# A change to a kernel

A Trainium2 kernel in raw Bass. Each change is traced through the code before it is run; then its result is given, and at the end why.

## The inputs

From the reference program:

~~~python
D_MODEL = 2048
BATCH = 1
SEQ = 256
DEPTH = 2
CHUNK = 64
N_MIXERS = 2
N_GDN_LAYERS = (DEPTH + 1) // 2
N_S5_LAYERS = DEPTH // 2
GDN_K_HEADS = 16
GDN_V_HEADS = 32
GDN_HEAD_K = 128
GDN_HEAD_V = 128
GDN_CONV = 4
GDN_KEY_DIM = GDN_K_HEADS * GDN_HEAD_K
GDN_VAL_DIM = GDN_V_HEADS * GDN_HEAD_V
GDN_CONV_DIM = 2 * GDN_KEY_DIM + GDN_VAL_DIM
GDN_PROJ_DIM = GDN_CONV_DIM + GDN_VAL_DIM + 2 * GDN_V_HEADS
S5_GROUP_CH = 16
S5_GROUPS = D_MODEL // S5_GROUP_CH
S5_STATE = 64
FF_DIM = 4 * D_MODEL
PLE_DIM = 256
NORM_EPS = 1e-6
L2_EPS = 1e-6
kernel_name = 'hybrid_gdn_s5_stream_encoder'
~~~

The reference program's inputs, by name, type and shape:

~~~text
x: float32 [1, 256, 2048]
p: float32 [2, 1, 256, 256]
norm_mix: float32 [2, 2048]
norm_mlp: float32 [2, 2048]
norm_ple: float32 [2, 2048]
norm_final: float32 [2048]
gdn_w_in: float32 [1, 2048, 12352]
gdn_conv_w: float32 [1, 4, 8192]
gdn_a_log: float32 [1, 32]
gdn_dt_bias: float32 [1, 32]
gdn_o_norm: float32 [1, 128]
gdn_w_out: float32 [1, 4096, 2048]
s5_w_in: float32 [1, 2048, 2048]
s5_lam_re: float32 [1, 128, 64]
s5_lam_im: float32 [1, 128, 64]
s5_log_step: float32 [1, 128]
s5_b_re: float32 [1, 128, 64, 16]
s5_b_im: float32 [1, 128, 64, 16]
s5_c_re: float32 [1, 128, 16, 64]
s5_c_im: float32 [1, 128, 16, 64]
s5_d: float32 [1, 2048]
s5_w_out: float32 [1, 2048, 4096]
mlp_w_up: float32 [2, 2048, 8192]
mlp_w_down: float32 [2, 8192, 2048]
ple_w_proj: float32 [2, 256, 2048]
ple_w_gate: float32 [2, 2048, 2048]
~~~

## The kernel

This version passes the check below. Parts that the changes do not touch are left out, as marked.

~~~python
import math
from contextlib import ExitStack
import concourse.bass as bass
from concourse import mybir
ALU = mybir.AluOpType
ACT = mybir.ActivationFunctionType
F32 = mybir.dt.float32
F32R = mybir.dt.float32r
def span(x, n):
    return slice(x, x + n) if isinstance(x, int) else bass.ds(x, n)
P = 128
NT = 256
D = 2048
KT = D // P
FF = 4 * D
KH = 16
QUARTERS = 4
QK = KT // QUARTERS
EPS = 1e-6
MAGIC = 12582912.0
C_ID, C_ONE, C_U, C_SAME, C_M16, C_L1, C_L2, C_HALF, C_T, C_PAR = 0, 128, 256, 384, 512, 640, 768, 896, 1152, 1408
C_EPS = 1414
V_MIX, V_MLP, V_PLE, V_FIN, V_D = 0, 32, 64, 96, 112
H_BETA, H_NGC, H_BHALF, H_BEXP, H_KD, H_COLS = 0, 4, 8, 12, 14, 16
GDN_CHUNKS = 6 * KH
LAM_PARAMS, N_PARAMS, SIDE_PARAMS = 4, 6, 10
UNITS = 32
TWO_PI_EXACT = 2 * math.pi
TWO_PI = 6.283185
PI_BELOW = 3.1415925
TP1, TP2 = 6.28125, 2029 / 2 ** 20
TP3 = 2 * math.pi - TP1 - TP2
class Sems:
    def __init__(self, nc, ctx):
        self._nc, self._ctx, self._made = nc, ctx, {}
    def __call__(self, name):
        if name not in self._made:
            self._made[name] = self._ctx.enter_context(self._nc.semaphore(name))
        return self._made[name]
def trunk(nc, t, out):
    with ExitStack() as ctx:
        S = Sems(nc, ctx)
        def sb(name, shape, dt=F32, scope=ctx):
            return scope.enter_context(nc.sbuf_tensor(name, shape, dt))
        bank = [ctx.enter_context(nc.psum_tensor(f"bank{i}", [P, 512], F32)) for i in range(8)]
# ... lines 46 to 89 left out
        def gs(name, shape, dt=F32):
            return sb(name, shape, dt, g1)
# ... lines 92 to 107 left out
        T = [gs(f"T{i}", [P, 4, P]) for i in range(4)]
# ... lines 109 to 117 left out
        def ls(name, shape, dt=F32):
            return sb(name, shape, dt, g2)
# ... lines 120 to 158 left out
        h_dram = nc.dram_tensor("h_scratch", (P, KT, NT), F32, kind="Internal").ap()
        gc_dram = nc.dram_tensor("gc_scratch", (2, KH, 2 * P), F32, kind="Internal").ap()
        b_dram = nc.dram_tensor("b_scratch", (UNITS, P, 512), F32, kind="Internal").ap()
        c_dram = nc.dram_tensor("c_scratch", (UNITS, P, 4, P), F32, kind="Internal").ap()
        r_dram = nc.dram_tensor("r_scratch", (UNITS, P, 2, P), F32, kind="Internal").ap()
        k_dram = nc.dram_tensor("k_scratch", (UNITS * 64, 224), F32, kind="Internal").ap()
        u_dram = nc.dram_tensor("u_scratch", (KT, P, NT), F32, kind="Internal").ap()
# ... lines 166 to 173 left out
        w_s5o_d = t["s5_w_out"][0].rearrange("(kt p) n -> p kt n", p=P)
        plan, n0, t0 = {}, GDN_CHUNKS, GDN_CHUNKS
        shapes = [("gout", 8, 4, 2)]
        for l in range(2):
# ... lines 178 to 182 left out
        for name, rounds, chunks, tiles in shapes:
            plan[name] = (n0, t0, rounds, chunks, tiles)
            n0 += rounds * chunks
            t0 += rounds * tiles
        N_CHUNKS = n0
        def landed_before(n):
            if n < GDN_CHUNKS:
                return n // 3 + 1
            m = n - GDN_CHUNKS
            return m // 4 + 1 + (GDN_CHUNKS // 3 if m % 4 < 3 else 0)
        def raw_slot(n):
            return n % 3 if n < GDN_CHUNKS else (n - GDN_CHUNKS) % 4
        def gc_rows(r):
            at = gc_dram[:, r, :] if isinstance(r, int) else gc_dram[:, span(r, 1), :].rearrange("b o q -> b (o q)")
            return at.unsqueeze(0).to_broadcast([P, 2, 2 * P])
        def load(sp, slot, src, split_done):
            if split_done is not None:
                sp.wait_ge(S("lo_ready"), split_done)
            sp.dma_start(raw[slot][:, :].rearrange("p (k n) -> p k n", k=KT), src).then_inc(S(f"raw_landed{slot}"), 16)
        def split_hi(eng, n, q, slot, landed, reused=True, par=None, later=0):
            if q == 0:
                eng.wait_ge(S(f"raw_landed{slot}"), 16 * landed)
            if reused:
                eng.wait_ge(S("weights_used"), 4 * n - 7 + q + later)
            c = slice(q * QK * P, (q + 1) * QK * P)
            eng.activation(w_hi[par][:, c], raw[slot][:, c], ACT.Copy).then_inc(S("hi_ready"), 1)
        def split_lo(eng, n, q, slot, par):
            eng.wait_ge(S("hi_ready"), 4 * n + q + 1)
            c = slice(q * QK * P, (q + 1) * QK * P)
            eng.tensor_tensor(w_lo[par][:, c], raw[slot][:, c], w_hi[par][:, c].bitcast(F32),
                              ALU.subtract).then_inc(S("lo_ready"), 1)
        def multiply(eng, n, q, par, tpar, rhs, k0=0, kend=KT, tile_free=None, last=False):
            if tile_free is not None:
                eng.wait_ge(S("acc_freed"), tile_free)
            eng.wait_ge(S("lo_ready"), 4 * n + q + 1)
            a = acc[tpar]
            for i in range(QK):
                kt = q * QK + i
                w = slice(kt * P, (kt + 1) * P)
                eng.matmul(a[:, :], w_hi[par][:, w], rhs[:, k0 + kt, :], start=(k0 + kt == 0), stop=False)
                mm = eng.matmul(a[:, 0:NT], w_lo[par][:, w], rhs[:, k0 + kt, 0:NT], start=False,
                                stop=(k0 + kt == kend - 1))
            mm.then_inc(S("weights_used"), 1)
        def half_copy(eng, n_end, tau, par, first=False, later=0):
            eng.wait_ge(S("weights_used"), 4 * n_end + later)
            if not first:
                eng.wait_ge(S("acc_freed"), tau - 1)
            eng.activation(half[:, par, :], acc[par][:, NT:2 * NT], ACT.Copy).then_inc(S("half_copied"), 1)
        def sum_halves(eng, tau, par, dst):
            eng.wait_ge(S("half_copied"), tau + 1)
            eng.tensor_tensor(dst, acc[par][:, 0:NT], half[:, par, :], ALU.add).then_inc(S("acc_freed"), 1)
        def norm_feed_scalar(eng, k, tile, gain, updated):
            eng.wait_ge(S("h_updated"), updated)
            first = isinstance(tile, int) and tile == 0
            eng.wait_ge(S("sq_summed"), tile + (KT * k + (2 if first else 1)))
            eng.activation(sqb[:, 0 if first else 1, :], h[:, span(tile, 1), :], ACT.Square).then_inc(S("squared"), 1)
            if gain is not None:
                norm_hi(eng, tile, gain)
        def norm_hi(eng, tile, gain):
            eng.activation(act[:, span(tile, 1), 0:NT], h[:, span(tile, 1), :], ACT.Copy,
                           scale=vec[:, span(tile + gain, 1)]).then_inc(S("norm_hi"), 1)
        def norm_lo(eng, k, tile, gain):
            eng.wait_ge(S("norm_hi"), tile + (KT * k + 1))
            eng.scalar_tensor_tensor(act[:, span(tile, 1), NT:2 * NT], h[:, span(tile, 1), :], vec[:, span(tile + gain, 1)],
                                     act[:, span(tile, 1), 0:NT].bitcast(F32), ALU.mult, ALU.subtract).then_inc(S("act_ready"), 1)
        def norm_add(eng, k, tile):
            if isinstance(tile, int) and tile == 0:
                return
            eng.wait_ge(S("squared"), tile + (KT * k + 1))
            eng.wait_ge(S("sq_summed"), tile + (KT * k + 1))
            eng.tensor_tensor(sqb[:, 0, :], sqb[:, 0, :], sqb[:, 1, :], ALU.add).then_inc(S("sq_summed"), 1)
        def norm_sum(eng, k):
            eng.wait_ge(S("sq_summed"), KT * (k + 1) + 1)
            eng.matmul(F[:, 0:NT], ones, sqb[:, 0, :], start=True, stop=True).then_inc(S("sq_summed"), 1)
        def norm_root(eng, k):
            eng.wait_ge(S("sq_summed"), 2 + KT * (k + 1))
            eng.activation(rms[:, :], F[:, 0:NT], ACT.Sqrt, scale=1.0 / D, bias=eps[:, 0:1]).then_inc(S("rms_root"), 1)
        def norm_scale(eng, k):
            eng.wait_ge(S("rms_root"), k + 1)
            eng.reciprocal(rms[:, :], rms[:, :]).then_inc(S("rms_ready"), 1)
            eng.wait_ge(S("rms_ready"), k + 1)
        def s5_rounds(eng, tile):
            for j in range(4):
                tile(0, j)
            with eng.Fori(1, 3) as i:
                for j in range(4):
                    tile(i, j)
            for j in range(4):
                tile(3, j)
        def ahead(i, j, d):
            return not isinstance(i, int) or 0 <= 4 * i + j + d < KT
        norm_of, h_done, upd = {}, {}, 0
# ... lines 275 to 282 left out
        K_FINAL, H_FINAL = k, upd
# ... lines 284 to 292 left out
        def idx(x, n=1):
            return slice(x, x + n) if isinstance(x, int) else bass.ds(x, n)
        def one_of(d, v):
            return d[v] if isinstance(v, int) else d[bass.ds(v, 1)][0]
        def s5_weights(eng, m):
            n0 = plan["s5in"][0]
            if m < KT:
                src = w_s5i_d[:, :, m * P:(m + 1) * P]
            else:
                j = m - KT
                src = w_s5o_d[:, :, (j % 2) * D + (j // 2) * P:(j % 2) * D + (j // 2 + 1) * P]
            load(eng, m % 4, src, 4 * (n0 + m) - 12)
        block = ctx.enter_context(nc.Block())
        @block.sync
        def _(sp):
# ... lines 308 to 328 left out
                col = 8192 + 256 * (KH - 1) + P * c
                load(sp, n % 3, w_in_d[:, :, col:col + P], 4 * (n - 2))
            def gout_src(i, j):
                return w_gout_d[j % 2][:, :, span(i * 256 + (j // 2) * P, P)] if not isinstance(i, int) else \
                    w_gout_d[j % 2][:, :, (2 * i + j // 2) * P:(2 * i + j // 2 + 1) * P]
            for j in range(4):
                n = GDN_CHUNKS + j
                if j == 3:
                    sp.wait_ge(S("mid_lo"), 1 + KH)
                    sp.wait_ge(S("h_saved"), 16)
                    sp.dma_start(h[:, :, :], h_dram).then_inc(S("h_loaded"), 16)
                load(sp, j, gout_src(0, j), 4 * (n - 2))
            def s5_parameters(v):
                if not isinstance(v, int) or v:
                    sp.wait_ge(S("spread"), v)
                for ri, nm in enumerate(("re", "im")):
                    sp.dma_start(b_in[:, ri, :, :], one_of(t[f"s5_b_{nm}"][0].rearrange(
                        "(c r g) p e -> c (g p) r e", g=2, r=2), v)).then_inc(S("bc_in"), 16)
                    sp.dma_start(c_in[0:64, ri, :], one_of(t[f"s5_c_{nm}"][0].rearrange(
                        "(c g) e p -> c (g e) p", g=4), v)).then_inc(S("bc_in"), 16)
                sp.dma_start(d_in[0:64, 0:1], one_of(t["s5_d"][0].rearrange("(c p o) -> c p o", p=64, o=1), v),
                             allow_slow_non_contiguous=True).then_inc(S("bc_in"), 16)
            def store_u(ct, j):
                sp.wait_ge(S("u_ready"), ct + 1)
                sp.dma_start(one_of(u_dram, ct), u[:, j % 2, :, :].rearrange("p t c -> p (t c)")).then_inc(S("u_saved"), 16)
            def load_uf(ct, j):
                if not isinstance(ct, int) or ct >= 4:
                    sp.wait_ge(S("y_done"), ct - 3)
                sp.wait_ge(S("u_saved"), ct * 16 + 16)
                src = one_of(u_dram, ct).rearrange("(a g) (t c) -> t g a c", g=32, t=4)
                for back in range(4):
                    sp.dma_start(uf[32 * back:32 * back + 32, j % 4, :, :], src[3 - back]).then_inc(S(f"u_in{j % 4}"), 16)
            def s5_tile(i, j):
                ct = i * 4 + j
                if ahead(i, j, 2):
                    store_u(ct + 2, j)
                    load_uf(ct + 2, j + 2)
            def sub_loads(name, i, j):
                n0 = plan[name][0]
                col = lambda step, off: span(i * step + off, P) if not isinstance(i, int) else slice(i * step + off, i * step + off + P)
                if name == "gout":
                    src = gout_src(i, j)
                elif name[:2] == "up":
                    src = w_up_d[int(name[2])][:, :, col(512, int(name[3]) * 4096 + j * P)]
                elif name[:4] == "down":
                    src = w_down_d[int(name[4])][2 * int(name[5]) + j % 2][:, :, col(256, (j // 2) * P)]
                elif name[:3] == "ple":
                    l = int(name[3])
                    src = w_gate_d[l][:, :, col(512, j * P)]
                elif name == "s5in":
                    src = w_s5i_d[:, :, col(512, j * P)]
                else:
                    src = w_s5o_d[:, :, col(256, (j % 2) * D + (j // 2) * P)]
                load(sp, j, src, i * 16 + (4 * (n0 + j) - (12 if name != "gout" else 8)))
                if name[:3] == "ple":
                    if l or not isinstance(i, int) or j >= 2:
                        sp.wait_ge(S("projected"), i * 4 + (16 * l + j - 1))
                    sp.dma_start(wp[:, j % 2, :, :], w_pp_d[l][:, :, col(512, j * P)]).then_inc(S(f"wp_in{j % 2}"), 16)
                if name in unit_of and j == 2:
                    s5_parameters(i + unit_of[name])
            for name, (n0, t0, rounds, chunks, tiles) in plan.items():
                first = 0
                if name == "ple0":
                    first = 1
                    for j in range(4):
                        sub_loads(name, 0, j)
                        if j == 1:
                            sp.wait_ge(S("C_ready"), UNITS)
                            sp.dma_start(pn[:, :, :], t["p"][0][0].rearrange("(b p) e -> p b e", p=P)).then_inc(S("p_in"), 16)
                if name == "s5in":
                    for j in range(4):
                        sub_loads(name, 0, j)
                    sp.wait_ge(S("b_saved"), 32 * UNITS)
                    sp.wait_ge(S("c_saved"), 16 * UNITS)
                    sp.wait_ge(S("k_saved"), 16 * UNITS)
                    for m in (4, 5):
                        s5_weights(sp, m)
                    for ct in range(2):
                        store_u(ct, ct)
                        load_uf(ct, ct)
                    s5_rounds(sp, s5_tile)
                    continue
                if name in ("gout", "s5out"):
                    first = 1
                with sp.Fori(first, rounds) as i:
                    for j in range(4):
                        sub_loads(name, i, j)
                if name == "s5out":
                    sp.wait_ge(S("s5_lo"), 1 + KT)
                    sp.dma_start(pn[:, :, :], t["p"][1][0].rearrange("(b p) e -> p b e", p=P)).then_inc(S("p_in"), 16)
            for i in range(8):
                sp.wait_ge(S("row_ready"), i + 1)
                sp.dma_start(out[0].rearrange("(b p) d -> b p d", p=P)[i % 2][:, (i // 2) * 512:(i // 2 + 1) * 512],
                             row_out[i]).then_inc(S(f"stored{i % 2}"), 16)
            for a in range(2):
                sp.wait_ge(S(f"stored{a}"), 64)
        @block.tensor
        def _(pe):
            for name in ("sq_summed", "sq_summed"):
                pe.sem_inc(S(name), 1)
            def turn_x(src, again):
                for g in range(8):
                    bk = (C, Dk, E, F)[g % 4]
                    if g >= 4:
                        pe.wait_ge(*((S("h0_ready"), g - 3) if again else (S("act_ready0"), 2 * (g - 4) + 2)))
                    for a in range(2):
                        for b in range(2):
                            mm = pe.transpose(bk[:, a * NT + b * P:a * NT + (b + 1) * P],
                                              src[:, b, (2 * g + a) * P:(2 * g + a + 1) * P], ident)
                    mm.then_inc(S("x_turned"), 1)
# ... lines 439 to 457 left out
            def ba_turn():
                pe.wait_ge(S("ba_out"), 2)
                for b in range(2):
                    for half_ in range(2):
                        mm = pe.matmul(A[:, b * 64:(b + 1) * 64], ba_out[:, half_ * NT + b * P:half_ * NT + (b + 1) * P],
                                       cf[:, 15, :], start=(half_ == 0), stop=(half_ == 1))
                mm.then_inc(S("ba_done"), 1)
            def squared_lengths(r):
                pe.wait_ge(S("sq_ready"), r + 1)
                pe.matmul(Dk[:, :], ones, sq[:, :, :].rearrange("p m q -> p (m q)"), start=True, stop=True).then_inc(S("ssum"), 1)
            def key_products(r):
                pe.wait_ge(S("qkn_ready"), r + 1)
                for b in range(2):
                    mm = pe.matmul(F[:, b * P:(b + 1) * P], kq[:, 1, b, :], kq[:, 1, b, :], start=True, stop=True)
                mm.then_inc(S("kk_done"), 1)
# ... lines 473 to 493 left out
            def four(bk, lhs, rhs, name, turn_=False):
                for m in range(4):
                    if turn_:
                        mm = pe.transpose(bk[:, m * P:(m + 1) * P], lhs[:, m, :], ident)
                    else:
                        mm = pe.matmul(bk[:, m * P:(m + 1) * P], lhs[:, m, :], rhs[:, m, :], start=True, stop=True)
                mm.then_inc(S(name), 1)
# ... lines 501 to 611 left out
            def head(r, last):
                for s in range(24):
                    if s < 8 or not last:
                        c, q = s // 4, s % 4
                        n = 6 * r + 4 + c
                        multiply(pe, n, q, c % 2, c % 2, act, tile_free=n - 1 if q == 0 else None)
                    if s == 16 and not last:
                        squared_lengths(r + 1)
                    core(r, s)
                    if s == 21 and not last:
                        key_products(r + 1)
# ... lines 623 to 625 left out
            def turn_p(l):
                pe.wait_ge(S("p_in"), 16 * (l + 1))
                for e in range(2):
                    for b in range(2):
                        mm = pe.transpose(E[:, e * NT + b * P:e * NT + (b + 1) * P], pn[:, b, e * P:(e + 1) * P], ident)
                mm.then_inc(S("p_turned"), 1)
            def turn_c(v):
                pe.wait_ge(S("c_spread"), v + 1)
                if not isinstance(v, int) or v:
                    pe.wait_ge(S("c_copied"), v)
                for e in range(2):
                    mm = pe.transpose(A[:, e * P:(e + 1) * P], c_blk[:, e, :, :].rearrange("p g q -> p (g q)"), ident)
                mm.then_inc(S("c_turned"), 1)
# ... lines 639 to 655 left out
            def state_inputs(ct, i, j):
                pe.wait_ge(S(f"u_in{j}"), i * 64 + 64)
                pe.wait_ge(S(f"b_in{j % 2}"), i * 32 + 16 * (j // 2 + 1))
                if ahead(i, j, -2):
                    pe.wait_ge(S("rotated_in"), ct - 1)
                for a in range(4):
                    for ri in range(2):
                        mm = pe.matmul((A, B)[j % 2][:, (2 * a + ri) * 64:(2 * a + ri + 1) * 64], m_b[:, j % 2, a, ri, :],
                                       uf[:, j, a, :], start=True, stop=True)
                mm.then_inc(S("v_done"), 1)
            def outputs(ct, i, j):
                pe.wait_ge(S(f"c_in{j % 2}"), i * 160 + 80 * (j // 2 + 1))
                pe.wait_ge(S("x_ready"), ct + 1)
                if not isinstance(ct, int) or ct >= 2:
                    pe.wait_ge(S("z_ready"), ct - 1)
                for a in range(4):
                    dst = (C, Dk)[j % 2][:, a * 64:(a + 1) * 64]
                    later = (C, Dk)[j % 2][:, a * 64 + 1:(a + 1) * 64]
                    pe.matmul(dst, m_t[:, j % 2, a, :], uf[:, j, a, :], start=True, stop=False)
                    pe.matmul(later, m_c[:, j % 2, a, 0, :], x[:, j % 2, 0, a, 0:63], start=False, stop=False)
                    mm = pe.matmul(later, m_c[:, j % 2, a, 1, :], x[:, j % 2, 1, a, 0:63], start=False, stop=True)
                mm.then_inc(S("y_done"), 1)
            def by_channel(ct, j):
                pe.wait_ge(S("z_ready"), ct + 1)
                if not isinstance(ct, int) or ct >= 2:
                    pe.wait_ge(S("s5_lo"), ct)
                for t_ in range(4):
                    for a in range(4):
                        mm = pe.matmul((E, F)[j % 2][32 * a:32 * a + 32, t_ * 64:(t_ + 1) * 64], ident[:, 32 * t_:32 * t_ + 32],
                                       z5[:, j % 2, a * 64:(a + 1) * 64], start=True, stop=True)
                mm.then_inc(S("z_turned"), 1)
            def back_one(i, j):
                return (i, j - 1) if j else (i - 1, 3)
            def s5_out_early(c, q):
                n0, t0 = plan["s5out"][0:2]
                pe.wait_ge(S("s5_lo"), 1 + QK * (q + 1))
                multiply(pe, n0 + c, q, c, c, mid, tile_free=t0 + c - 1 if q == 0 else None)
            def s5_in_tile(i, j):
                n0, t0 = plan["s5in"][0:2]
                ct = i * 4 + j
                state_inputs(ct, i, j)
                for q in range(QUARTERS):
                    if ahead(i, j, 3):
                        multiply(pe, ct + (n0 + 3), q, (j + 1) % 2, (j + 1) % 2, act, tile_free=ct + (t0 + 2) if q == 0 else None)
                    elif q < 2:
                        s5_out_early(*((0, 0), (0, 1), (1, 0), (1, 1), (0, 2), (1, 2))[2 * (j - 1) + q])
                    if q == 0 and ahead(i, j, -1):
                        outputs(ct - 1, *back_one(i, j))
                    if q == 1 and ahead(i, j, -2):
                        by_channel(ct - 2, j)
            for name, (n0, t0, rounds, chunks, tiles) in plan.items():
                if name[:3] == "ple":
                    if name == "ple1":
                        turn_p(1)
                        pe.wait_ge(S("pT_ready"), 2)
                if name == "s5in":
                    for q in range(QUARTERS):
                        pe.wait_ge(S("act_ready"), 1 + KT * norm_of[name] + QK * (q + 1))
                        multiply(pe, n0, q, 0, 0, act, tile_free=t0 - 1 if q == 0 else None)
                        if q == 1:
                            norm_sum(pe, norm_of[name])
                    for c in (1, 2):
                        for q in range(QUARTERS):
                            multiply(pe, n0 + c, q, c % 2, c % 2, act, tile_free=t0 + c - 1 if q == 0 else None)
                    s5_rounds(pe, s5_in_tile)
                    outputs(KT - 1, 3, 3)
                    for ct in (KT - 2, KT - 1):
# ... lines 723 to 726 left out
                def product_round(i):
                    for j in range(2 if name == "s5out" and isinstance(i, int) else 0, 4):
                        n = i * 4 + (n0 + j)
                        two = tiles == 2
                        tj = j // 2 if two else j
                        tau = i * tiles + (t0 + tj)
                        for q in range(QUARTERS):
                            if name in norm_of and j == 0 and isinstance(i, int):
# ... lines 735 to 739 left out
                            multiply(pe, n, q, j % 2, tj % 2, act if tiles == 4 and name != "s5out" else mid,
                                     k0=KT * (j % 2) if two else 0, kend=2 * KT if two else KT,
                                     tile_free=tau - 1 if q == 0 and (not two or j % 2 == 0) else None)
                            if q == 1 and name in norm_of and j == 0 and isinstance(i, int):
                                norm_sum(pe, norm_of[name])
# ... lines 745 to 777 left out
        def _(se):
# ... lines 779 to 781 left out
            def link(ins):
                link_n[0] += 1
                ins.then_inc(S("scalar_setup"), 1)
                se.wait_ge(S("scalar_setup"), link_n[0])
                return ins
            def A_(dst, src, f=ACT.Copy, **kw):
                return se.activation(dst, src, f, **kw)
# ... lines 789 to 851 left out
            A_(ga[:, 11, :], ga[:, 11, :], ACT.Exp).then_inc(S("setup_functions"), 1)
            def gate_tanh(n, par, src, ready, v_ready, first=False):
                se.wait_ge(S(ready), v_ready)
                if not first:
                    se.wait_ge(S("gated"), n - 1)
                A_(tanh[:, par, :], src, ACT.Tanh, scale=0.5).then_inc(S("tanh_ready"), 1)
            fl = lambda a: a[:, :, :].rearrange("p m q -> p (m q)")
            def squares(r, gated):
                se.wait_ge(S("gated"), gated)
                A_(fl(sq), y[:, 0:2, :].rearrange("p a n -> p (a n)"), ACT.Square).then_inc(S("sq_ready"), 1)
            def inverse_lengths(r, o_too):
                se.wait_ge(S("ssum"), r + 1)
                A_(fl(rn), Dk[:, :], ACT.Ln, scale=0.25, bias=eps[:, 0:1]).then_inc(S("lengths_read"), 1)
                if o_too:
                    o_lengths(r - 1)
                se.wait_ge(S("lengths_read"), r + 1)
                A_(fl(rn), fl(rn), ACT.Exp, scale=-0.5).then_inc(S("qk_inverse"), 1)
                if o_too:
                    o_inverse(r - 1)
            def o_lengths(r):
                se.wait_ge(S("osum_done"), r + 1)
                A_(fl(orn), E[:, :], ACT.Ln, scale=1.0 / (128 * 128), bias=eps[:, 0:1]).then_inc(S("o_log"), 1)
            def o_inverse(r):
                se.wait_ge(S("o_log"), r + 2)
                A_(fl(orn), fl(orn), ACT.Exp, scale=-0.5).then_inc(S("o_inverse"), 1)
# ... lines 877 to 1026 left out
            def splits(i, name, j):
                n0, t0, rounds, chunks, tiles = plan[name]
                s = (j + 1) % 4
                n = i * 4 + (n0 + j + 1)
                first_out = name == "s5out" and isinstance(i, int)
                if first_out and j == 0:
                    return
                for q in range(QUARTERS):
                    split_hi(se, n, q, s, i + landed_before(n0 + j + 1), par=(j + 1) % 2,
                             later=q if first_out and j == 1 and q >= 2 else 0)
            def tile_post(name, i, j, tj):
# ... lines 1038 to 1047 left out
                elif name == "s5out" and j % 2:
                    se.wait_ge(S("acc_freed"), tau + 1)
                    A_(tanh[:, 1, :], summed[:, 1, :], ACT.Tanh, scale=0.5).then_inc(S("glu_tanh"), 1)
                if name in feeds and (name != "s5out" or j % 2):
# ... lines 1052 to 1054 left out
            def unit_out(v):
# ... lines 1056 to 1063 left out
                se.wait_ge(S("C_ready"), v + 1)
                se.dma_start(one_of(c_dram, v), c_pow[:, :, :, 32:160].rearrange("p a r q -> p (a r) q")).then_inc(S("c_saved"), 16)
                se.wait_ge(S("b_copied"), v + 1)
                se.dma_start(one_of(b_dram, v), b_out[:, :]).then_inc(S("b_saved"), 16)
            def kernel_out(v):
                se.wait_ge(S("K_ready"), v + 1)
                se.dma_start(k_dram[idx(v * 64, 64)], k_out[0:64, :]).then_inc(S("k_saved"), 16)
            def c_turned_out(v):
                se.wait_ge(S("c_turned"), v + 1)
                if not isinstance(v, int) or v:
                    se.wait_ge(S("c_saved"), v * 16)
                A_(c_pow[:, :, :, 0:32].rearrange("p a r q -> p r a q"),
                   A[:, 0:NT].rearrange("p (r q) -> p r q", r=2)[:, :, 0:64].rearrange("p r (a q) -> p r a q", a=2)
                   ).then_inc(S("c_copied"), 1)
            def rotations(v):
                se.wait_ge(S("turns_ready"), v + 1)
                if not isinstance(v, int) or v:
                    se.wait_ge(S("b_saved"), v * 32)
                fl2 = lambda a: a.rearrange("p a n -> p (a n)")
                A_(fl2(r_out[:, 0, :, :]), fl2(chunk_turns[:, :, :]), ACT.Abs).then_inc(S("turn_sized"), 1)
                A_(fl2(r_out[:, 1, :, :]), fl2(chunk_turns[:, :, :]), ACT.Sin, scale=TWO_PI)
                se.wait_ge(S("turn_sized"), v + 1)
                A_(fl2(r_out[:, 0, :, :]), fl2(r_out[:, 0, :, :]), ACT.Sin, scale=-TWO_PI,
                   bias=tcol[:, 5:6]).then_inc(S("rot_made"), 1)
                se.wait_ge(S("rot_made"), v + 1)
                se.dma_start(one_of(r_dram, v), r_out[:, :, :, :].rearrange("p s a n -> p s (a n)")).then_inc(S("b_saved"), 16)
            def s5_unit(i, name, j):
                v = i + unit_of[name]
                if j == 0 and (not isinstance(v, int) or v):
                    unit_out(v - 1)
                if j == 1:
                    c_turned_out(v)
                if j == 2:
                    rotations(v)
                    if not isinstance(v, int) or v:
                        kernel_out(v - 1)
            def gelu(step, ct, j):
                if step == 0:
                    se.wait_ge(S("y_done"), ct + 1)
                    if not isinstance(ct, int) or ct:
                        se.wait_ge(S("z_ready"), ct)
                    A_(gl[:, 0, :], (C, Dk)[j % 2][:, 0:NT], ACT.Square, scale=math.sqrt(0.044715)).then_inc(S("gelu_sq"), 1)
                elif step == 1:
                    se.wait_ge(S("gelu_arg"), ct + 1)
                    A_(gl[:, 0, :], gl[:, 1, :], ACT.Tanh, scale=math.sqrt(2 / math.pi)).then_inc(S("gelu_tanh"), 1)
            def s5_hi(ct, i, j):
                se.wait_ge(S("z_turned"), ct + 1)
                A_(mid[:, idx(ct), 0:NT].rearrange("p o (c t) -> p (o c) t", t=4), (E, F)[j % 2][:, 0:NT].rearrange("p (t c) -> p c t", t=4),
                   scale=0.5).then_inc(S("s5_hi"), 1)
            def back(i, j, d):
                return (i, j - d) if j >= d else (i - 1, j - d + 4)
            def s5_tile(i, j):
                n0, t0 = plan["s5in"][0:2]
                ct = i * 4 + j
                if ahead(i, j, 2):
                    half_copy(se, ct + (n0 + 3), ct + (t0 + 2), j % 2)
                if ct + 6 < KT + 4:
                    s5_weights(se, ct + 6)
                for q in range(QUARTERS):
                    if ahead(i, j, 2):
                        split_hi(se, ct + (n0 + 4), q, j, i + landed_before(n0 + j + 4), par=j % 2)
                    if q == 2 and ahead(i, j, -1):
                        gelu(0, ct - 1, (j + 3) % 4)
                if ahead(i, j, -1):
                    gelu(1, ct - 1, (j + 3) % 4)
                if ahead(i, j, -2):
                    s5_hi(ct - 2, *back(i, j, 2))
# ... lines 1131 to 1187 left out
        def _(gp):
# ... lines 1189 to 1214 left out
            TT = gp.tensor_tensor
            done = [0]
            def step(ins, v=0, first=0):
                ins.then_inc(S("pool_step"), 1)
                done[0] += 1
                gp.wait_ge(S("pool_step"), v * UNIT_STEPS + first + done[0])
            UNIT_STEPS = 16
# ... lines 1222 to 1250 left out
            BASE = done[0]
# ... lines 1252 to 1323 left out
            def kernel_diagonal(v):
                gp.wait_ge(S("k_copied"), v + 1)
                TT(k_out[0:64, 96:128], k_out[0:64, 96:128], d_blk[0:64, :], ALU.add).then_inc(S("K_ready"), 1)
                gp.wait_ge(S("K_ready"), v + 1)
# ... lines 1328 to 1331 left out
            def load_b(ct, i, j):
                gp.dma_start(m_b[:, j % 2, :, :, :].rearrange("p (h a) r q -> p h (a r q)", h=2),
                             b_dram[idx(ct * 2, 2)].rearrange("h p x -> p h x")).then_inc(S(f"b_in{j % 2}"), 16)
            def load_r(ct, j):
                for h in range(2):
                    gp.dma_start(m_r[:, j % 2, :, 2 * h:2 * h + 2, :].rearrange("p s a n -> p s (a n)"),
                                 one_of(r_dram, ct * 2 + h)).then_inc(S(f"r_in{j % 2}"), 16)
            def load_c(ct, j):
                gp.dma_start(m_c[:, j % 2, :, :, :].rearrange("p (h a) r q -> p h (a r q)", h=2),
                             c_dram[idx(ct * 2, 2)].rearrange("h p x q -> p h (x q)")).then_inc(S(f"c_in{j % 2}"), 16)
                rows_ = k_dram[idx(ct * P, P)].rearrange("(a g) k -> g a k", g=32)
                for back in range(4):
                    gp.dma_start(m_t[32 * back:32 * back + 32, j % 2, :, :],
                                 rows_[:, :, 32 * back:32 * back + P]).then_inc(S(f"c_in{j % 2}"), 16)
# ... lines 1346 to 1353 left out
            gp.wait_ge(S("h_updated"), 1 + h_done["s5in"])
            def s5_tile(i, j):
                ct = i * 4 + j
                a = j % 2
                if ahead(i, j, -1):
                    gp.wait_ge(S("x_ready"), ct)
                gp.wait_ge(S("scanned"), ct + 1)
                gp.tensor_tensor(x_sin[:, :, :, :], st[:, :, :, :], m_r[:, a, 1, :, :].unsqueeze(2).to_broadcast([P, 4, 2, 64]),
                                 ALU.mult).then_inc(S("st_read"), 1)
                gp.wait_ge(S("st_read"), ct + 1)
                gp.wait_ge(S("x_turned_by_cos"), ct + 1)
                if ahead(i, j, -1):
                    gp.wait_ge(S("y_done"), ct)
                gp.tensor_tensor(x[:, a, 0, :, :], x_cos[:, :, 0, :], x_sin[:, :, 1, :], ALU.subtract)
                gp.tensor_tensor(x[:, a, 1, :, :], x_cos[:, :, 1, :], x_sin[:, :, 0, :], ALU.add).then_inc(S("x_ready"), 1)
                if ahead(i, j, 2):
                    load_b(ct + 2, i, j)
                    load_r(ct + 2, j)
                if ahead(i, j, 1):
                    load_c(ct + 1, j + 1)
            s5_rounds(gp, s5_tile)
        @block.vector
        def _(ve):
# ... lines 1377 to 1379 left out
            def link(ins):
                link_n[0] += 1
                ins.then_inc(S("vector_setup"), 1)
                ve.wait_ge(S("vector_setup"), link_n[0])
            TT, TS, STT = ve.tensor_tensor, ve.tensor_scalar, ve.scalar_tensor_tensor
# ... lines 1385 to 1494 left out
            link(TS(onorm[:, :], onorm[:, :], 0.5 * 128 ** -0.5, None, ALU.mult))
            def gate(n, par, dst):
                ve.wait_ge(S("tanh_ready"), n + 1)
                STT(dst, tanh[:, par, :], 1.0, dst, ALU.add, ALU.mult).then_inc(S("gated"), 1)
            def take(n, j):
                sum_halves(ve, n, n % 2, pre[:, j, 3:NT + 3])
            def conv(hd, n, j):
                fi = 4 * hd + j
                tile = (hd, hd + 16, 2 * hd + 32, 2 * hd + 33)[j]
                at = span(tile, 1) if not isinstance(tile, int) else slice(tile, tile + 1)
                ve.tensor_copy(conv_f[:, j, :].unsqueeze(2), conv_w[:, :, at]).then_inc(S("taps_ready"), 1)
                ve.wait_ge(S("acc_freed"), n + 1)
                ve.wait_ge(S("taps_ready"), fi + 1)
                TS(y[:, j, :], pre[:, j, 0:NT], conv_f[:, j, 0:1], None, ALU.mult).then_inc(S("tap_added"), 1)
                for k in range(1, 4):
                    ve.wait_ge(S("tap_added"), 3 * fi + k)
                    ins = STT(y[:, j, :], pre[:, j, k:k + NT], conv_f[:, j, k:k + 1], y[:, j, :], ALU.mult, ALU.add)
                    ins.then_inc(S("tap_added" if k < 3 else "conv_done"), 1)
            def gate(n, par, dst):
                ve.wait_ge(S("tanh_ready"), n + 1)
                STT(dst, tanh[:, par, :], 1.0, dst, ALU.add, ALU.mult).then_inc(S("gated"), 1)
            fl = lambda a: a[:, :, :].rearrange("p m q -> p (m q)")
            def scalars(r):
                at = span(r, 1) if not isinstance(r, int) else slice(r, r + 1)
                ve.tensor_copy(hs[:, :].unsqueeze(1), gt[:, at, :]).then_inc(S("hs_ready"), 1)
            def unit_qk(r):
                ve.wait_ge(S("qk_inverse"), r + 1)
                STT(fl(qkn), y[:, 0:2, :].rearrange("p a n -> p (a n)"), 0.5, fl(rn), ALU.mult,
                    ALU.mult).then_inc(S("qkn_ready"), 1)
            def key_matrix(r):
                ve.wait_ge(S("kk_done"), r + 1)
                ve.wait_ge(S("dec_ready"), r + 1)
                ve.wait_ge(S("hs_ready"), r + 1)
                for m in range(4):
                    b = m // 2
                    last = STT(Mp[:, m, :], F[:, b * P:(b + 1) * P], hs[:, H_BETA + m:H_BETA + m + 1], dec[:, m, :],
                               ALU.mult, ALU.mult)
                last.then_inc(S("M_ready"), 1)
                ve.wait_ge(S("M_ready"), r + 1)
                TT(Pm[:, :, :], Mp[:, :, :], M16N.unsqueeze(1).to_broadcast([P, 4, P]), ALU.mult).then_inc(S("P_ready"), 1)
# ... lines 1535 to 1642 left out
            def head(r, last):
                for s in range(24):
                    if s < 8 or not last:
                        m = 5 + s // 4
                        split_lo(ve, 6 * r + m, s % 4, 0 if last and m == 6 else m % 3, m % 2)
                    if s == 19 and not last:
                        unit_qk(r + 1)
                    core(r, s)
                    around(r, s, last)
            with ve.Fori(0, KH - 1) as r:
                head(r, False)
            head(KH - 1, True)
            def times_rms(tau, a, count):
                ve.wait_ge(S("acc_freed"), tau + 1)
                TT(summed[:, a, :], summed[:, a, :], rms[:, :], ALU.mult).then_inc(S("scaled"), 1)
                ve.wait_ge(S("scaled"), count)
            def tile_post(name, i, j, tj):
                n0, t0, rounds, chunks, tiles = plan[name]
                tau = i * tiles + (t0 + tj)
                a = tj % 2
                if name[:2] == "up":
                    tile = 32 * (2 * int(name[2]) + int(name[3])) + j + 1
                    sum_halves(ve, tau, a, summed[:, a, :])
                    times_rms(tau, a, i * 4 + (scaled_before[name] + j + 1))
                    ve.wait_ge(S("hidden_lo"), i * 4 + max(tile - 1, 1))
                    STT(normed[:, a, :], summed[:, a, :], 0.0, summed[:, a, :], ALU.max, ALU.mult).then_inc(S("hidden"), 1)
# ... lines 1669 to 1671 left out
                elif name[:3] == "ple":
                    sum_halves(ve, tau, a, summed[:, a, :])
                    times_rms(tau, a, i * 4 + (scaled_before[name] + j + 1))
                    ct = i * 4 + (16 * int(name[3]) + j)
                    ve.wait_ge(S("projected"), ct + 1)
# ... lines 1677 to 1682 left out
                elif name == "s5out":
                    if not a:
                        ve.wait_ge(S("glu_ready"), 1 + i * 2 + j // 2)
                    sum_halves(ve, tau, a, summed[:, a, :])
                    if a:
                        pair = i * 2 + j // 2
# ... lines 1689 to 1694 left out
                else:
                    ve.wait_ge(S("h_updated"), 1 + i * 2 + (h_done[name] + tj))
                    sum_halves(ve, tau, a, summed[:, a, :])
                    ve.wait_ge(S("acc_freed"), tau + 1)
                    hv = h[:, span(i * 2 + tj, 1), :]
                    TT(hv, hv, summed[:, a, :], ALU.add).then_inc(S("h_updated"), 1)
                if name in feeds and feeds[name][1] is not None and (name != "s5out" or j % 2):
                    norm_lo(ve, feeds[name][0], i * 2 + j // 2, feeds[name][1])
                    norm_add(ve, feeds[name][0], i * 2 + j // 2)
                if name[:3] == "ple" and not (isinstance(i, int) and i * 4 + j < 2):
                    norm_add(ve, feeds[name][0], i * 4 + (j - 1))
            def gelu(step, ct, j):
                if step == 0:
                    ve.wait_ge(S("gelu_sq"), ct + 1)
                    STT(gl[:, 1, :], gl[:, 0, :], 1.0, (C, Dk)[j % 2][:, 0:NT], ALU.add, ALU.mult).then_inc(S("gelu_arg"), 1)
                else:
                    ve.wait_ge(S("gelu_tanh"), ct + 1)
                    if not isinstance(ct, int) or ct >= 2:
                        ve.wait_ge(S("z_turned"), ct - 1)
                    STT(z5[:, j % 2, :], gl[:, 0, :], 1.0, (C, Dk)[j % 2][:, 0:NT], ALU.add, ALU.mult).then_inc(S("z_ready"), 1)
            def s5_lo(ct, j):
                ve.wait_ge(S("s5_hi"), ct + 1)
                tok = lambda a: a.rearrange("p o (c t) -> p (o c) t", t=4)
                STT(tok(mid[:, idx(ct), NT:2 * NT]), (E, F)[j % 2][:, 0:NT].rearrange("p (t c) -> p c t", t=4), 0.5, tok(mid[:, idx(ct), 0:NT]).bitcast(F32), ALU.mult,
                    ALU.subtract).then_inc(S("s5_lo"), 1)
            def input_ready(ct, tau, par):
                sum_halves(ve, tau, par, summed[:, par, :])
                ve.wait_ge(S("acc_freed"), tau + 1)
                if not isinstance(ct, int) or ct >= 2:
                    ve.wait_ge(S("u_saved"), ct * 16 - 16)
                by_turn = lambda a: a.rearrange("p (c t) -> p t c", t=4)
                TT(u[:, par, :, :], by_turn(summed[:, par, :]), by_turn(rms[:, :]), ALU.mult).then_inc(S("u_ready"), 1)
            def s5_tile(i, j):
                n0, t0 = plan["s5in"][0:2]
                ct = i * 4 + j
                a = j % 2
                split = lambda q: split_lo(ve, ct + (n0 + 4), q, j, j % 2) if ahead(i, j, 2) else None
                cos, sin = (m_r[:, a, k, :, :].unsqueeze(2).to_broadcast([P, 4, 2, 64]) for k in range(2))
                if ahead(i, j, 2):
                    input_ready(ct + 2, ct + (t0 + 2), j % 2)
                split(0)
                ve.wait_ge(S("v_done"), ct + 1)
                ve.wait_ge(S(f"r_in{a}"), i * 64 + 32 * (j // 2 + 1))
                V = (A, B)[a][:, :].rearrange("p (a r c) -> p a r c", a=4, r=2)
                TT(in_cos[:, :, :, :], V, cos, ALU.mult)
                TT(in_sin[:, :, :, :], V, sin, ALU.mult).then_inc(S("rotated_in"), 1)
                split(1)
                ve.wait_ge(S("rotated_in"), ct + 1)
                if ahead(i, j, -1):
                    ve.wait_ge(S("st_read"), ct)
                TT(st[:, :, 0, :], in_cos[:, :, 0, :], in_sin[:, :, 1, :], ALU.add)
                TT(st[:, :, 1, :], in_cos[:, :, 1, :], in_sin[:, :, 0, :], ALU.subtract).then_inc(S("st_ready"), 1)
                split(2)
                ve.wait_ge(S("st_ready"), ct + 1)
                for pr in range(4):
                    decay = s5v[:, 0, idx(ct * 4 + pr)].to_broadcast([P, 64])
                    for e in range(2):
                        last = ve.tensor_tensor_scan(st[:, pr, e, :], decay, st[:, pr, e, :], 0.0, ALU.mult, ALU.add)
                last.then_inc(S("scanned"), 1)
                split(3)
                ve.wait_ge(S("scanned"), ct + 1)
                if ahead(i, j, -1):
                    ve.wait_ge(S("x_ready"), ct)
                TT(x_cos[:, :, :, :], st[:, :, :, :], cos, ALU.mult).then_inc(S("x_turned_by_cos"), 1)
                if ahead(i, j, -1):
                    gelu(0, ct - 1, (j + 3) % 4)
                    gelu(1, ct - 1, (j + 3) % 4)
                if ahead(i, j, -2):
                    s5_lo(ct - 2, (j + 2) % 4)
            def splits(i, name, j):
                n0 = plan[name][0]
                if name == "s5out" and isinstance(i, int) and j == 0:
                    return
                for q in range(QUARTERS):
                    split_lo(ve, i * 4 + (n0 + j + 1), q, (j + 1) % 4, (j + 1) % 2)
            for name, (n0, t0, rounds, chunks, tiles) in plan.items():
                last_phase = name == list(plan)[-1]
                if name == "gout":
                    ve.wait_ge(S("h_loaded"), 16)
                elif h_done[name]:
                    ve.wait_ge(S("h_updated"), 1 + h_done[name])
                if name == "s5in":
                    norm_add(ve, norm_of[name], KT - 1)
                    with ve.Fori(0, KT // 2) as i:
                        for a in range(2):
                            norm_lo(ve, norm_of[name], i * 2 + a, gain_of[name])
                    norm_scale(ve, norm_of[name])
                    for c in (1, 2, 3):
                        for q in range(QUARTERS):
                            split_lo(ve, n0 + c, q, c, c % 2)
                        if c < 3:
                            input_ready(c - 1, t0 + c - 1, c - 1)
                    s5_rounds(ve, s5_tile)
                    for step in range(2):
                        gelu(step, KT - 1, 3)
                    for j in (2, 3):
                        s5_lo(12 + j, j)
                    continue
                def product_round(i):
                    for j in range(4):
                        splits(i, name, j)
                        if name in norm_of and j == 0 and isinstance(i, int):
                            norm_scale(ve, norm_of[name])
                        if tiles == 4 or j % 2:
                            tile_post(name, i, j, j if tiles == 4 else j // 2)
                product_round(0)
                with ve.Fori(1, rounds - 1 if last_phase else rounds) as i:
                    product_round(i)
                if last_phase:
                    for j in range(4):
                        if j < 3:
                            splits(rounds - 1, name, j)
                        if tiles == 4 or j % 2:
                            tile_post(name, rounds - 1, j, j if tiles == 4 else j // 2)
            norm_add(ve, K_FINAL, KT - 1)
            ve.wait_ge(S("h_updated"), 1 + H_FINAL)
# ... lines 1811 to 1814 left out
_INS = ["x", "p", "norm_mix", "norm_mlp", "norm_ple", "norm_final", "gdn_w_in", "gdn_conv_w", "gdn_a_log",
# ... lines 1816 to 1830 left out
def kernel(**inputs):
# ... lines 1832 to 1837 left out
    for name in _INS + ["constants"]:
        a = _constants() if name == "constants" else _np.ascontiguousarray(inputs[name])
        arrays[f"in_{name}_dram"] = a
        tensors[name] = nc.dram_tensor(f"in_{name}_dram", a.shape, _mybir.dt.from_np(a.dtype), kind="ExternalInput").ap()
    out = nc.dram_tensor("out_0_dram", (1, NT, D), _mybir.dt.float32, kind="ExternalOutput").ap()
# ... lines 1843 to 1846 left out
~~~

## The check

Each version is built for the chip and then run in the instruction-level simulator with its race detector on. The run must end, and the outputs must be finite and agree with the reference within bounds. A version can fail by a data race, a semaphore race, a deadlock, NaN or inf, wrong values, a read of memory that it has not written, or a refusal by the build. The simulator fills memory that was never written with NaN and refuses most reads of bytes that still belong to an earlier tile.

## Change 1, to the kernel above

~~~diff
--- before.py
+++ after.py
@@ -350,11 +350,11 @@
                              allow_slow_non_contiguous=True).then_inc(S("bc_in"), 16)
             def store_u(ct, j):
                 sp.wait_ge(S("u_ready"), ct + 1)
-                sp.dma_start(one_of(u_dram, ct), u[:, j % 2, :, :].rearrange("p t c -> p (t c)")).then_inc(S("u_saved"), 16)
-            def load_uf(ct, j):
+                sp.dma_start(one_of(u_dram, ct), u[:, j % 2, :, :].rearrange("p t c -> p (t c)")).then_inc(S(f"u_saved{j % 2}"), 16)
+            def load_uf(ct, i, j):
                 if not isinstance(ct, int) or ct >= 4:
                     sp.wait_ge(S("y_done"), ct - 3)
-                sp.wait_ge(S("u_saved"), ct * 16 + 16)
+                sp.wait_ge(S(f"u_saved{j % 2}"), i * 32 + 16 * (j // 2 + 1))
                 src = one_of(u_dram, ct).rearrange("(a g) (t c) -> t g a c", g=32, t=4)
                 for back in range(4):
                     sp.dma_start(uf[32 * back:32 * back + 32, j % 4, :, :], src[3 - back]).then_inc(S(f"u_in{j % 4}"), 16)
@@ -362,7 +362,8 @@
                 ct = i * 4 + j
                 if ahead(i, j, 2):
                     store_u(ct + 2, j)
-                    load_uf(ct + 2, j + 2)
+                if ahead(i, j, -1) and ahead(i, j, 1):
+                    load_uf(ct + 1, (ct + 1) // 4, (ct + 1) % 4)
             def sub_loads(name, i, j):
                 n0 = plan[name][0]
                 col = lambda step, off: span(i * step + off, P) if not isinstance(i, int) else slice(i * step + off, i * step + off + P)
@@ -405,8 +406,9 @@
                         s5_weights(sp, m)
                     for ct in range(2):
                         store_u(ct, ct)
-                        load_uf(ct, ct)
-                    s5_rounds(sp, s5_tile)
+                        load_uf(ct, 0, ct)
+                    for ct in range(KT):
+                        s5_tile(ct // 4, ct % 4)
                     continue
                 if name in ("gout", "s5out"):
                     first = 1
@@ -1717,11 +1719,11 @@
                 tok = lambda a: a.rearrange("p o (c t) -> p (o c) t", t=4)
                 STT(tok(mid[:, idx(ct), NT:2 * NT]), (E, F)[j % 2][:, 0:NT].rearrange("p (t c) -> p c t", t=4), 0.5, tok(mid[:, idx(ct), 0:NT]).bitcast(F32), ALU.mult,
                     ALU.subtract).then_inc(S("s5_lo"), 1)
-            def input_ready(ct, tau, par):
+            def input_ready(ct, tau, par, stored):
                 sum_halves(ve, tau, par, summed[:, par, :])
                 ve.wait_ge(S("acc_freed"), tau + 1)
-                if not isinstance(ct, int) or ct >= 2:
-                    ve.wait_ge(S("u_saved"), ct * 16 - 16)
+                if stored is not None:
+                    ve.wait_ge(S(f"u_saved{par}"), stored)
                 by_turn = lambda a: a.rearrange("p (c t) -> p t c", t=4)
                 TT(u[:, par, :, :], by_turn(summed[:, par, :]), by_turn(rms[:, :]), ALU.mult).then_inc(S("u_ready"), 1)
             def s5_tile(i, j):
@@ -1731,7 +1733,7 @@
                 split = lambda q: split_lo(ve, ct + (n0 + 4), q, j, j % 2) if ahead(i, j, 2) else None
                 cos, sin = (m_r[:, a, k, :, :].unsqueeze(2).to_broadcast([P, 4, 2, 64]) for k in range(2))
                 if ahead(i, j, 2):
-                    input_ready(ct + 2, ct + (t0 + 2), j % 2)
+                    input_ready(ct + 2, ct + (t0 + 2), j % 2, i * 32 + 16 * (j // 2 + 1))
                 split(0)
                 ve.wait_ge(S("v_done"), ct + 1)
                 ve.wait_ge(S(f"r_in{a}"), i * 64 + 32 * (j // 2 + 1))
@@ -1783,7 +1785,7 @@
                         for q in range(QUARTERS):
                             split_lo(ve, n0 + c, q, c, c % 2)
                         if c < 3:
-                            input_ready(c - 1, t0 + c - 1, c - 1)
+                            input_ready(c - 1, t0 + c - 1, c - 1, None)
                     s5_rounds(ve, s5_tile)
                     for step in range(2):
                         gelu(step, KT - 1, 3)
~~~

### Trace

1. The diff, hunk by hunk.
 - `store_u` now increments `u_saved0` or `u_saved1` by parity `j % 2`, where it used to increment `u_saved`.
 - `load_uf` takes `i`, and waits for `u_saved{j % 2}` at `i * 32 + 16 * (j // 2 + 1)`. It touches `u_dram`, `uf[..., j % 4]` and `u_in{j % 4}`.
 - `s5_tile` on the sync engine stores tile `ct + 2` but loads tile `ct + 1`, and skips the load when ct is 0 or 15.
 - The prologue calls `load_uf(ct, 0, ct)`, and `s5_rounds` becomes a plain Python loop over 16 tiles.
 - `input_ready` on the vector engine takes `stored` and waits for `u_saved{par}`; its three kinds of call pass `None` or a count. It touches `u[:, par]` and `u_ready`.

2. Which tiles does the sync engine now store and load? The prologue does store 0, load 0, store 1, load 1. At ct=0, `ahead(0,0,2)` holds, so store 2 is issued, and `ahead(0,0,-1)` is 0 <= -1, false, so nothing is loaded. At ct=1 come store 3 and load 2. At ct=7 come store 9 and load 8. At ct=13 come store 15 and load 14. At ct=14 the store test is 16 < 16, false, and load 15 runs. At ct=15 both tests fail. Stores 0 to 15 and loads 0 to 15 each occur once, in ascending order.

3. Is the parity right for a store of `ct + 2` called with `j`? Tile `ct + 2` has parity `j % 2`, equal to its own. For example ct=1 stores tile 3 from `u[:, 1]` into `u_saved1`. The writer is `input_ready(ct + 2, ..., j % 2, ...)`, so it fills the same half, and `sp.wait_ge(S("u_ready"), ct + 1)` with ct set to 3 waits for four fills. `u_ready` is incremented only by the vector engine, once per tile.

4. Does `load_uf` wait for its own store? For tile 2, i=0 and j=2 give 16 * 2 = 32 on `u_saved0`, reached by stores 0 and 2. For tile 8, i=2 and j=0 give 64 + 16 = 80, five stores of parity 0: 0, 2, 4, 6, 8. For tile 15, i=3 and j=3 give 96 + 32 = 128, eight odd stores. In general 16 * (ct // 2 + 1). The DRAM row is therefore completely written before `src[3 - back]` is read.

5. Can other increments meet that wait? Two stores may now be in flight: at ct=1 store 3 is issued while store 2 may still be running, and load 2 waits afterwards. With one semaphore this would be the fault: the Trainium skill's DMA page says that the early engine completions of a later transfer on a shared semaphore can fill the count of an earlier one. Here the two are on different semaphores. The next store on `u_saved0` after store 2 is store 4, issued at ct=2. That is after load 2 at ct=1, whose wait for 32 precedes it on the same queue. Likewise store 11 on `u_saved1` is issued at ct=9, after load 9 at ct=8 waited for 80. No more than one store per semaphore is unfinished; each full value has one meaning.

6. Is `u[:, par]` safe to overwrite? `input_ready(ct + 2)` must follow the end of store `ct`. At ct=0 the argument is 0 + 16 = 16 on `u_saved0`, store 0. At ct=5 (i=1, j=1) it is 32 + 16 = 48 on `u_saved1`, stores 1, 3 and 5, and tile 7 is about to be written. At ct=13 (i=3, j=1) it is 96 + 16 = 112, seven odd stores ending in 13. Store `ct + 2` cannot yet have been issued, because it needs the `u_ready` that follows this very write. The first two calls pass `None` for tiles 0 and 1, fills of halves 0 and 1 that no earlier store has read. Inside the `Fori`, `i * 32 + ...` is the same form of expression as `i * 64 + 32 * (...)` in the `r_in` wait beside it.

7. Is `uf[..., j % 4]` safe to overwrite? For tile 4 the load waits `y_done` at 1, i.e. outputs(0) done; outputs(0) is the last reader of slot 0, after state_inputs(0) on the same queue. For tile 15, `y_done` at 12 means outputs(11), slot 3. `outputs` attaches the increment to its last matmul, and the skill states that matmuls complete in program order.

8. Does the later load close a cycle? State_inputs(t) needs load t, now issued in sync tile t-1 behind store t+1. Store t+1 needs `input_ready(t + 1)`, the first action of vector tile t-1.
 That needs the accumulator of tile t+1, multiplied by PE tile t-2 (`ct + (n0 + 3)` at ct=t-2), and the half copy at scalar tile t-1. It also needs vector tile t-2 finished: its scan needs state_inputs(t-2), its `gelu(0, t-3)` needs outputs(t-3), issued in PE tile t-2 at q=0, and its `s5_lo(t-4)` needs by_channel(t-4), issued in PE tile t-2 at q=1.
 Nothing in this chain needs state_inputs(t). With t=5: load 5 follows store 6, which needs PE tile 3, whose state_inputs(3) used load 3 from sync tile 2.

9. Does scalar or pool close one instead? Scalar tile t-2 does `gelu` for t-3 after its splits, and its `split_hi` for chunk t+2 waits for chunk t, multiplied in PE tile t-3. Pool `x_ready` for t-2 needs `scanned` for t-2 and `y_done` for t-3. Both come from PE tile t-2 or before. At the start, load 2 follows store 3, needing `input_ready(3)` in vector tile 1, which needs chunk 3 multiplied in PE tile 0, and state_inputs(0) uses load 0. It resolves. At the end, load 14 follows store 15 (PE tile 12), and load 15 has no store before it.

10. `u_in{j}`: tile t+4 reuses the semaphore of tile t, but its load waits for `y_done` of t, after PE's wait at `i * 64 + 64`. With i=1, four loads of 16 twice give 128, as asked.

11. Does the unrolled Python loop build? Every index is an integer, so `one_of` takes `d[v]`, and waits are constants; rounds 0 and 3 took that path before. One more semaphore name exists than before (two for one). The full list of names is partly left out, so the total cannot be formed. A left-out line waiting on the old `u_saved` is not visible, and every printed use has been renamed.

12. Weighing. The riskiest new access is the load of `u_dram[ct + 1]` while store `ct + 2` is in flight. It is closed by `sp.wait_ge(S(f"u_saved{j % 2}"), i * 32 + 16 * (j // 2 + 1))` on a semaphore with only one unfinished store. The reuse of `u` and `uf` is ordered, and the delayed load makes no cycle. The version is expected to pass, with a small doubt for unseen lines and the semaphore total.

Verdict before the run: it passes the check (chance of passing: 91 in 100).

### Result

The version passed the check. It also gave the right result on a Trainium2 chip.

## Why change 1 passed

A near version failed with a semaphore race:

~~~text
SemaphoreRace: SP (I-525) waits for semaphore $126 u_saved >= 48, which can be met by SP (I-521) (incremented it to 48) and also by SP (I-523) (incremented it to 64): on hardware the wait may pass after either.
~~~

From that version to this one (the hunks that bear on the fault; 2 others are left out):

~~~diff
--- before.py
+++ after.py
@@ -351,9 +351,9 @@
             def store_u(ct, j):
                 sp.wait_ge(S("u_ready"), ct + 1)
-                sp.dma_start(one_of(u_dram, ct), u[:, j % 2, :, :].rearrange("p t c -> p (t c)")).then_inc(S("u_saved"), 16)
-            def load_uf(ct, j):
+                sp.dma_start(one_of(u_dram, ct), u[:, j % 2, :, :].rearrange("p t c -> p (t c)")).then_inc(S(f"u_saved{j % 2}"), 16)
+            def load_uf(ct, i, j):
                 if not isinstance(ct, int) or ct >= 4:
                     sp.wait_ge(S("y_done"), ct - 3)
-                sp.wait_ge(S("u_saved"), ct * 16 + 16)
+                sp.wait_ge(S(f"u_saved{j % 2}"), i * 32 + 16 * (j // 2 + 1))
                 src = one_of(u_dram, ct).rearrange("(a g) (t c) -> t g a c", g=32, t=4)
                 for back in range(4):
@@ -364,5 +364,5 @@
                     store_u(ct + 2, j)
                 if ahead(i, j, -1) and ahead(i, j, 1):
-                    load_uf(ct + 1, j + 1)
+                    load_uf(ct + 1, (ct + 1) // 4, (ct + 1) % 4)
             def sub_loads(name, i, j):
                 n0 = plan[name][0]
@@ -1719,9 +1720,9 @@
                 STT(tok(mid[:, idx(ct), NT:2 * NT]), (E, F)[j % 2][:, 0:NT].rearrange("p (t c) -> p c t", t=4), 0.5, tok(mid[:, idx(ct), 0:NT]).bitcast(F32), ALU.mult,
                     ALU.subtract).then_inc(S("s5_lo"), 1)
-            def input_ready(ct, tau, par):
+            def input_ready(ct, tau, par, stored):
                 sum_halves(ve, tau, par, summed[:, par, :])
                 ve.wait_ge(S("acc_freed"), tau + 1)
-                if not isinstance(ct, int) or ct >= 2:
-                    ve.wait_ge(S("u_saved"), ct * 16 - 16)
+                if stored is not None:
+                    ve.wait_ge(S(f"u_saved{par}"), stored)
                 by_turn = lambda a: a.rearrange("p (c t) -> p t c", t=4)
                 TT(u[:, par, :, :], by_turn(summed[:, par, :]), by_turn(rms[:, :]), ALU.mult).then_inc(S("u_ready"), 1)
@@ -1733,5 +1734,5 @@
                 cos, sin = (m_r[:, a, k, :, :].unsqueeze(2).to_broadcast([P, 4, 2, 64]) for k in range(2))
                 if ahead(i, j, 2):
-                    input_ready(ct + 2, ct + (t0 + 2), j % 2)
+                    input_ready(ct + 2, ct + (t0 + 2), j % 2, i * 32 + 16 * (j // 2 + 1))
                 split(0)
                 ve.wait_ge(S("v_done"), ct + 1)
~~~

The easiest place to break is the load after the reordering. Sync now issues store `ct + 2` and then loads `ct + 1`, so at ct=1 stores 2 and 3 can both be unfinished when load 2 waits.

The passing kernel called `load_uf(ct + 2, j + 2)` straight after `store_u(ct + 2, j)`. Its wait drained each store before the next one was issued, so one `u_saved` was enough.

In the near version load 2 waits for 2 * 16 + 16 = 48 on the shared `u_saved`. The message has I-521 bring it to 48 and I-523 to 64. By the counts these are likely stores 2 and 3, with I-525 the wait of load 2.

Here `.then_inc(S(f"u_saved{j % 2}"), 16)` puts store 3 on `u_saved1`. Load 2 waits for 32 on `u_saved0`, which only stores 0 and 2 can fill. Store 4, the next on that semaphore, is issued at ct=2, after that wait.

The vector side follows: `ve.wait_ge(S(f"u_saved{par}"), stored)` asks for 16 before tile 2 is written, met by store 0.

The rule comes from the message and from the Trainium skill's DMA page, which asks for one semaphore per in-flight slot because a later DMA's early increments can fill an earlier one's count.

The trace in hindsight. The forecast was right. Step 5 decided it: stores 2 and 3 overlap, each semaphore has at most one unfinished store, and store 11 at ct=9 follows load 9's wait for 80 at ct=8. Recounting agrees, as do the 48, 112 and 128 of steps 4 and 6.

Step 1 is false in "its three kinds of call": `input_ready` has two printed call sites, one passing a count and one passing `None`. Nothing rested on it.

The counts of steps 8 and 9 hold; for t=5, load 5 follows store 6, which needs PE tile 3. Step 9 is false in "after its splits": the scalar `s5_tile` calls `gelu(0, ct - 1, (j + 3) % 4)` at `q == 2`, before the fourth `split_hi`, and only `gelu(1, ...)` follows all four. The conclusion stands, because that `gelu` needs outputs(t-3), which PE tile t-2 issues at q=0 without state_inputs(t).

Step 11 left open the semaphore total and a possible hidden wait on `u_saved`. The pass and the right result on the chip settle both for this build.

To carry over. When a change lets a second DMA be issued before the wait for the first, check whether both increment one semaphore. If they are split by parity, recount every wait on both engines and confirm that each increment a wait does not count is ordered after that wait or after the increments it counts.
